# A change to a kernel

A Trainium2 kernel in raw Bass. Each change is traced through the code before it is run; then its result is given, and at the end why.

## The inputs

From the reference program:

~~~python
D_MODEL = 1024
BATCH = 1
SEQ = 256
DEPTH = 2
RMS_EPS = 1e-6
L2_EPS = 1e-6
NEG_INF = -1e30
DN_HEADS = 4
DN_HEAD_DIM = 128
DN_WIDTH = DN_HEADS * DN_HEAD_DIM
DN_CONV = 4
DN_CHUNK = 64
SC_GROUPS = 4
SC_WIDTH = SC_GROUPS * 128
SC_CONV = 3
SWA_Q_HEADS = 16
SWA_KV_HEADS = 2
SWA_HEAD_DIM = 64
SWA_WINDOW = 128
SWA_BLOCK = 128
FFN_DIM = 3584
N_EXPERTS = 8
TOP_K = 2
EXPERT_DIM = 3584
EVEN_IN_SIZES = (DN_WIDTH, DN_WIDTH, DN_WIDTH,
                 DN_WIDTH,
                 DN_HEADS, DN_HEADS,
                 SC_WIDTH, SC_WIDTH, SC_WIDTH)
EVEN_IN = sum(EVEN_IN_SIZES)
EVEN_MIX = DN_WIDTH + SC_WIDTH
ODD_IN_SIZES = (SWA_Q_HEADS * SWA_HEAD_DIM, SWA_KV_HEADS * SWA_HEAD_DIM, SWA_KV_HEADS * SWA_HEAD_DIM)
ODD_IN = sum(ODD_IN_SIZES)
ODD_MIX = SWA_Q_HEADS * SWA_HEAD_DIM
kernel_name = "hybrid_deltanet_shortconv_swa_moe"
_drawn_inputs = setup_inputs
def setup_inputs(seed: int = 0) -> dict:
    key = jax.random.key(seed)
    ks = iter(jax.random.split(key, 32))
    f32 = jnp.float32
    ne = (DEPTH + 1) // 2
    no = DEPTH // 2
    def dense(shape, fan_in):
        return jax.random.normal(next(ks), shape, f32) * (fan_in ** -0.5)
    def gain(shape):
        return 1.0 + 0.05 * jax.random.normal(next(ks), shape, f32)
    x = jax.random.normal(next(ks), (BATCH, SEQ, D_MODEL), f32)
    a_init = jax.random.uniform(next(ks), (ne, DN_HEADS), f32, 1.0, 16.0)
    dt = jnp.exp(jax.random.uniform(next(ks), (ne, DN_HEADS), f32,
                                    float(np.log(1e-3)), float(np.log(1e-1))))
    return {
        "x": x,
        "ev_norm1": gain((ne, D_MODEL)),
        "ev_w_in": dense((ne, D_MODEL, EVEN_IN), D_MODEL),
        "ev_conv_qkv": dense((ne, DN_CONV, 3 * DN_WIDTH), DN_CONV),
        "ev_a_log": jnp.log(a_init),
        "ev_dt_bias": dt + jnp.log(-jnp.expm1(-dt)),
        "ev_o_norm": gain((ne, DN_HEAD_DIM)),
        "ev_conv_sc": dense((ne, SC_CONV, SC_WIDTH), SC_CONV),
        "ev_w_out": dense((ne, EVEN_MIX, D_MODEL), EVEN_MIX),
        "ev_norm2": gain((ne, D_MODEL)),
        "ev_ffn_w1": dense((ne, D_MODEL, FFN_DIM), D_MODEL),
        "ev_ffn_w3": dense((ne, D_MODEL, FFN_DIM), D_MODEL),
        "ev_ffn_w2": dense((ne, FFN_DIM, D_MODEL), FFN_DIM),
        "od_norm1": gain((no, D_MODEL)),
        "od_w_in": dense((no, D_MODEL, ODD_IN), D_MODEL),
        "od_q_norm": gain((no, SWA_HEAD_DIM)),
        "od_k_norm": gain((no, SWA_HEAD_DIM)),
        "od_sinks": 0.5 * jax.random.normal(next(ks), (no, SWA_Q_HEADS), f32),
        "od_w_out": dense((no, ODD_MIX, D_MODEL), ODD_MIX),
        "od_norm2": gain((no, D_MODEL)),
        "od_router": dense((no, D_MODEL, N_EXPERTS), D_MODEL),
        "od_moe_w1": dense((no, N_EXPERTS, D_MODEL, EXPERT_DIM), D_MODEL),
        "od_moe_w3": dense((no, N_EXPERTS, D_MODEL, EXPERT_DIM), D_MODEL),
        "od_moe_w2": dense((no, N_EXPERTS, EXPERT_DIM, D_MODEL), EXPERT_DIM),
    }
def setup_inputs(seed=0):
    import zlib
    import numpy as np
    out = dict(_drawn_inputs(seed))
    spreads = {}
    factors = {'od_q_norm': 2.837, 'od_k_norm': 2.747, 'od_sinks': 16.594}
    for name, (base, spread) in spreads.items():
        noise = np.random.default_rng([zlib.crc32(name.encode()), seed]).standard_normal(out[name].shape)
        drawn = base * np.exp(spread * noise) if base else spread * noise
        out[name] = __import__('jax').numpy.asarray(drawn.astype(out[name].dtype))
    for name, factor in factors.items():
        out[name] = (out[name] * factor).astype(out[name].dtype)
    return out
~~~

## The kernel

This version passes the check below. Parts that the changes do not touch are left out, as marked.

~~~python
from contextlib import ExitStack
import numpy as np
import concourse.bass as bass
from concourse import mybir
F32 = mybir.dt.float32
F32R = mybir.dt.float32r
I32 = mybir.dt.int32
ALU = mybir.AluOpType
ACT = mybir.ActivationFunctionType
AX = mybir.AxisListType
P = 128
D = 1024
T = 256
TT = T // P
KD = D // P
H = 4
GW = 512
F = 3584
NF = F // GW
FC = GW // P
NE = 8
CAP = P
QH, KVH, HD = 16, 2, 64
GRP = QH // KVH
UNIT = KD * GW
HALF = UNIT // 2
NS = 3
EPS = 1e-6
NEG = -1e30
LEVELS = 7
U_Q, U_K, U_V, U_CG, U_XIN, U_BG, U_Z, U_OUT0, U_FFN = 0, 1, 2, 3, 4, 5, 6, 7, 9
U_IN1 = U_FFN + 3 * NF
U_OUT1 = U_IN1 + 3
U_ROUTER = U_OUT1 + 2
U_MOE = U_ROUTER + 1
U_PASS = 3 * NF * NE
# ... lines 37 to 59 left out
def build_program(nc, a, out):
    with ExitStack() as ctx:
# ... lines 62 to 102 left out
        Achunk = view(raw[0], TT * GW, TT, H, P)
        zs = ar(6180, H, T)
        ysc = ar(7204, H, T)
        cgx = ar(8228, H, 2 + T)
# ... lines 107 to 114 left out
        rr = sm(320, 2, TT, H)
# ... lines 116 to 139 left out
        convw, scw = sm(116, 3 * H, 4), sm(164, H, 3)
# ... lines 141 to 145 left out
        ps = [ctx.enter_context(nc.psum_tensor(f"ps{n}", [P, GW], F32)) for n in range(8)]
        H1, H3, TP, Y = ps[0:2], ps[2:4], ps[4:6], ps[6:8]
        def heads(t):
            return t[:, :].rearrange("p (h i) -> p h i", i=P)
        def pairs(t):
            return t[:, :].rearrange("p (k t) -> p k t", k=2)
        raw_full = sem("raw_full0 raw_full1 raw_full2")
        hi_ready, lo_ready, unit_used = sem("hi_ready lo_ready unit_used")
        dve_step, = sem("dve_step")
# ... lines 155 to 163 left out
            def link(ins):
                steps["dve"] += 1
                ins.then_inc(dve_step, 1)
                dve.wait_ge(dve_step, steps["dve"])
            return link
        def load(sp, u, s, dst, src):
            if not (isinstance(u, int) and u < NS):
                sp.wait_ge(lo_ready, 2 * (u - NS + 1))
            sp.dma_start(dst, src).then_inc(raw_full[s], 16)
        def split_hi(act, u, s, n, size=UNIT):
            act.wait_ge(raw_full[s], 16 * (n + 1))
            if not (isinstance(u, int) and u < NS):
                act.wait_ge(unit_used, u - NS + 1)
            for h in range(2):
                part = slice(h * size // 2, (h + 1) * size // 2)
                act.copy(whi[s][:, part], raw[s][:, part]).then_inc(hi_ready, 1)
        def split_lo(dve, u, s, size=UNIT, halves=(0, 1)):
            for h in halves:
                part = slice(h * size // 2, (h + 1) * size // 2)
                dve.wait_ge(hi_ready, 2 * u + h + 1)
                dve.tensor_tensor(wlo[s][:, part], raw[s][:, part], whi[s][:, part].bitcast(F32),
                                  ALU.subtract).then_inc(lo_ready, 1)
# ... lines 186 to 207 left out
        def act_norm(act, n, src, between=()):
# ... lines 209 to 211 left out
            act.activation(rs, ss, ACT.Sqrt).then_inc(n_rt, 1)
            for work in between:
                work()
            for b in range(4):
                act.wait_ge(hT_ps, 4 * n + b + 1)
                act.copy(hThi[:, 2 * b:2 * b + 2, :], pairs(ps[b])).then_inc(hThi_ready, 1)
        def dve_norm(dve, n, link, before=(), between=()):
# ... lines 219 to 221 left out
            dve.tensor_scalar(ss, ss, 1.0 / D, EPS, ALU.mult, ALU.add).then_inc(n_ms, 1)
# ... lines 223 to 267 left out
        def first_loads(sp, u0, w1, w3, order=(0, 1, 2)):
# ... lines 269 to 280 left out
        def act_silu(act, tiles, u, g):
            act.wait_ge(unit_used, u + 1)
# ... lines 283 to 286 left out
        def act_aT(act, g):
            act.wait_ge(aT_ps, g - 2 * NF + 1)
            act.copy(aThi[:, 0], heads(TP[0])).then_inc(aThi_ready, 1)
        def dve_gate(dve, tiles, u, g):
            dve.wait_ge(unit_used, u + 1)
# ... lines 292 to 294 left out
        def dve_aT(dve, g):
            dve.wait_ge(aThi_ready, g + 1)
            dve.tensor_tensor(aTlo[:, 0], heads(TP[0]), aThi[:, 0].bitcast(F32), ALU.subtract).then_inc(aTlo_ready, 1)
        def pe_up(pe, u, s, to):
            tokens_by_columns(pe, u, to[:, :], 0, s=s, left=(xghi, xglo)).then_inc(unit_used, 1)
        def pe_turn(pe, g):
            pe.wait_ge(a_ready, g + 1)
            for c in range(FC):
                ins = pe.transpose(TP[0][:, c * P:c * P + P], actf[:, 0, c * P:c * P + P], ident)
            ins.then_inc(aT_ps, 1)
# ... lines 305 to 321 left out
        PROJ = [ps[4:6], ps[6:8], ps[0:2]]
# ... lines 323 to 326 left out
        PAIR = [slice(0, 2), slice(2, 4)]
        NAT = [4, 5, 2, 3]
        BLOCKS = [(t, b) for t in range(TT) for b in range(2)]
        brow_taken, tap_ready = sem("brow_taken tap_ready")
        with nc.Block() as block:
            @block.sync
            def _(sp):
                sp.dma_start(xres[:, :, :], a["x"][0].rearrange("(t p) d -> p t d", p=P)).then_inc(x_in, 16)
                sp.dma_start(gain, a["ev_norm1"].to_broadcast([P, D])).then_inc(gain_in, 16)
                for u in range(U_FFN):
                    load(sp, u, u % NS, *even_unit(u))
                first_loads(sp, U_FFN, ffn_col(w1f), ffn_col(w3f), order=(1, 2, 0))
            @block.scalar
            def _(act):
# ... lines 341 to 351 left out
                def take(n, dst):
                    act.wait_ge(unit_used, n + 1)
                    for b in range(2):
                        act.copy(dst[:, PAIR[b], :], pairs(PROJ[BANKS[n]][b])).then_inc(proj_taken, 1)
# ... lines 356 to 361 left out
                for n in range(3):
                    take(n, conv_in[n][:, :, 3:3 + T])
                    act.wait_ge(proj_taken, 2 * n + 2)
# ... lines 365 to 368 left out
                take(3, cgx[:, :, 2:2 + T])
                hi_u(act, U_Z)
                for n, x in enumerate((Q, K)):
                    act.wait_ge(conv_done, n + 1)
                    act.activation(x, x, ACT.Silu).then_inc(silu_done, 1)
                for n, x in enumerate((Q, K)):
                    act.wait_ge(silu_done, n + 1)
# ... lines 376 to 388 stand in the diff
                act.wait_ge(unit_used, 7)
                for b in range(2):
                    act.activation(zs[:, PAIR[b], :], pairs(PROJ[2][b]), ACT.Silu).then_inc(proj_taken, 1)
                for t, b in BLOCKS:
                    act.wait_ge(tri_init, 2 * t + b + 1)
                    act.copy(Tm[t][:, PAIR[b]], heads(ps[4 + 2 * t + b])[:, PAIR[0]]).then_inc(T_ready, 1)
                for n in range(1, LEVELS):
                    for t, b in BLOCKS:
                        act.wait_ge(m1_ps, 4 * (n - 1) + 2 * t + b + 1)
                        act.copy(M1[t][:, PAIR[b]], heads(ps[2 * t + b])[:, PAIR[0]]).then_inc(m1_ready, 1)
                act.wait_ge(u_ps, 1)
                act.copy(Vn[:, 0], heads(ps[0])).then_inc(u_ready, 1)
                act.wait_ge(u_ps, 3)
                act.copy(wT, heads(ps[2])).then_inc(u_ready, 1)
                act.wait_ge(s1_ps, 1)
                act.copy(S1, heads(ps[3])).then_inc(s1_ready, 1)
                for t in range(TT):
# ... lines 406 to 408 left out
                    act.activation(om[:, t, :], om[:, t, :], ACT.Sqrt).then_inc(o_rt, 1)
                act.wait_ge(row_ps, 6)
                act.dma_start(xres[:, :, :], a["x"][0].rearrange("(t p) d -> p t d", p=P)).then_inc(x_again, 16)
                act.wait_ge(mix_ready, 2)
                for n, x in enumerate((Q, ysc)):
# ... lines 414 to 419 left out
            def _(dve):
# ... lines 421 to 423 left out
                dve.memset(cgx[:, :, 0:2], 0.0).then_inc(pads, 1)
# ... lines 425 to 445 left out
                for n in range(8, 0, -1):
                    link(dve.scalar_tensor_tensor(t6, t6, 1.0 / (2 * n + 1), t5, ALU.add, ALU.mult))
                link(dve.scalar_tensor_tensor(t6, t6, 1.0, t4, ALU.add, ALU.mult))
                link(dve.tensor_scalar(pre, pre, 0.0, None, ALU.max))
                link(dve.scalar_tensor_tensor(t6, t6, 2.0, pre, ALU.mult, ALU.add))
                link(dve.scalar_tensor_tensor(gdec, t6, -1.0, over_heads(alog, TT), ALU.mult, ALU.mult))
                link(dve.tensor_scalar(eb, eb, 1.0, None, ALU.add))
# ... lines 453 to 461 left out
                def conv(dst, src, w, taps):
                    if taps == 3:
                        for c in range(H):
                            dve.tensor_scalar(dst[:, c, :], src[:, c, 0:T], w[:, c, 0:1], None, ALU.mult).then_inc(dve_step, 1)
                        steps["dve"] += H
                        dve.wait_ge(dve_step, steps["dve"])
                    for j in range(1, taps):
                        for c in range(H):
                            ins = dve.scalar_tensor_tensor(dst[:, c, :], src[:, c, j:j + T], w[:, c, j:j + 1],
                                                           dst[:, c, :], ALU.mult, ALU.add)
                            if j < taps - 1:
                                ins.then_inc(dve_step, 1)
                        if j < taps - 1:
                            steps["dve"] += H
                            dve.wait_ge(dve_step, steps["dve"])
                    return ins
                for n, x in enumerate((Q, K, V)):
                    dve.wait_ge(tap_ready, H * n + H)
                    conv(x, conv_in[n], convw[:, H * n:H * n + H], 4).then_inc(conv_done, 1)
                    if n < 2:
                        lo_u(dve, U_XIN + n)
                dve.wait_ge(proj_taken, 8)
                dve.wait_ge(unit_used, 5)
                for b in range(2):
# ... lines 486 to 491 stand in the diff
                    link(dve.tensor_tensor(attnT[:, t], heads(ps[2 + t]), along(Gc[:, t, :], P), ALU.subtract))
# ... lines 493 to 509 stand in the diff
                link(dve.tensor_tensor(kd, kd, rk[:, 0, :], ALU.mult))
                link(dve.tensor_scalar(so, rq, float(P) ** -0.5, None, ALU.mult))
                link(dve.tensor_tensor(so2, so, so, ALU.mult))
                link(dve.tensor_scalar(so2, so2, 1.0 / P, None, ALU.mult))
                for t in range(TT):
# ... lines 515 to 531 stand in the diff
                    return dve.tensor_tensor(Aoff[t][:, PAIR[b]], Achunk[:, t, PAIR[b]], over_heads(lev[:, n], 2),
                                             ALU.mult)
                for t in range(TT):
                    dve.wait_ge(kk_ps, 2 * t + 1)
                    link(dve.tensor_tensor(Achunk[:, t], heads(ps[NAT[2 * t]]), Achunk[:, t], ALU.mult))
                    for b in range(2):
                        link(off(0, t, b))
                        dve.tensor_tensor(Bm[t][:, PAIR[b]], over_heads(ident, 2), Aoff[t][:, PAIR[b]],
                                          ALU.subtract).then_inc(B_ready, 1)
                for t in range(TT):
                    dve.wait_ge(kk_ps, 2 * t + 2)
                    dve.tensor_tensor(attnT[:, t], heads(ps[NAT[2 * t + 1]]), attnT[:, t], ALU.mult).then_inc(kk_taken, 1)
# ... lines 544 to 546 left out
                dve.wait_ge(eG_ready, 1)
                dve.tensor_tensor(Q[:, :, P:T], Q[:, :, P:T], eG, ALU.mult).then_inc(qdec_ready, 1)
                for n in range(1, LEVELS):
# ... lines 550 to 553 left out
                    if 2 <= n <= 5:
                        u = U_OUT0 + n // 4
                        split_lo(dve, u, u % NS, halves=(n % 2,))
                    for t, b in BLOCKS:
                        j = 4 * (n - 1) + 2 * t + b
                        dve.wait_ge(upd_ps, j + 1)
                        if n < LEVELS - 1:
                            dve.wait_ge(T_ready, j + 1)
                            dve.tensor_tensor(Tm[t][:, PAIR[b]], Tm[t][:, PAIR[b]], heads(ps[4 + 2 * t + b])[:, PAIR[0]],
                                              ALU.subtract).then_inc(T_ready, 1)
                        dve.wait_ge(B_ready, j + 1)
                        dve.tensor_tensor(Bm[t][:, PAIR[b]], Bm[t][:, PAIR[b]], heads(ps[4 + 2 * t + b])[:, PAIR[1]],
                                          ALU.subtract).then_inc(B_ready, 1)
                dve.wait_ge(u_ps, 2)
                link(dve.tensor_copy(Vn[:, 1], heads(ps[1])))
                dve.wait_ge(ws_ps, 1)
                dve.tensor_tensor(Vn[:, 1], Vn[:, 1], heads(ps[5]), ALU.subtract).then_inc(vnew_ready, 1)
                dve.wait_ge(proj_taken, 14)
                for t in range(TT):
                    dve.wait_ge(o_ssq, t + 1)
                    link(dve.tensor_tensor(om[:, t, :], ps[7][:, t * H:t * H + H], so2[:, t, :], ALU.mult))
                    dve.tensor_scalar(om[:, t, :], om[:, t, :], EPS, None, ALU.add).then_inc(o_ms, 1)
                    x = Q[:, :, t * P:t * P + P]
                    link(dve.scalar_tensor_tensor(x, heads(O[t]), onorm, zs[:, :, t * P:t * P + P], ALU.mult, ALU.mult))
# ... lines 578 to 581 left out
                for t in range(TT):
                    dve.wait_ge(row_ps, 5 + t)
                    x = Q[:, :, t * P:t * P + P]
                    dve.tensor_tensor(x, x, heads(ps[t]), ALU.mult).then_inc(mix_ready, 1)
                for n, x in enumerate((Q, ysc)):
# ... lines 587 to 591 left out
                for n in range(4):
# ... lines 593 to 595 left out
                    dve.wait_ge((out_ps, unit_used)[t], (h + 1, U_OUT0 + h + 1)[t])
                    x = xres[:, t, h * GW:h * GW + GW]
                    dve.tensor_tensor(x, x, ps[n][:, :], ALU.add).then_inc(out_added, 1)
            @block.tensor
            def _(pe):
# ... lines 601 to 605 left out
                for k in range(KD):
                    ins = product(pe, ps[1][0:2 * H, 0:T], wh[:, k], wl[:, k], hThi[:, k, :], hTlo[:, k, :],
                                  k == 0, k == KD - 1)
                ins.then_inc(ab_done, 1)
# ... lines 610 to 616 stand in the diff
                        ch = slice(c * P, c * P + P)
                        to = pairs(PROJ[BANKS[n]][c // 2])[:, c % 2, :]
                        for k in range(KD):
                            ins = product(pe, to, wh[:, k, ch], wl[:, k, ch], hThi[:, k, :], hTlo[:, k, :],
                                          k == 0, k == KD - 1)
                    ins.then_inc(unit_used, 1)
                def rows(n0, bank):
                    for n in range(TT):
                        pe.wait_ge(row_ready, n0 + n + 1)
                        pe.matmul(ps[bank + n][:, :], ones, rowbuf[n].rearrange("p h i -> p (h i)"), start=True,
                                  stop=True).then_inc(row_ps, 1)
                project(0)
# ... lines 629 to 633 left out
                project(1)
# ... lines 635 to 638 left out
                for n in range(2, 5):
                    project(n)
                    if n == 3:
                        rows(0, 2)
# ... lines 643 to 645 left out
                        for h in range(H):
                            at = 64 + (n * TT + t) * H + h
                            ins = pe.matmul(ps[0][:, at:at + 1], sq[n][:, h, t * P:t * P + P], ones[:, 0:1],
                                            start=True, stop=True)
# ... lines 650 to 663 stand in the diff
                    tok = slice(t * P, t * P + P)
                    for h in range(H):
# ... lines 666 to 673 stand in the diff
                    for h in range(2):
                        ins = pe.transpose(heads(ps[4 + 2 * t + b])[:, h, :], Bm[t][:, 2 * b + h], ident)
                    ins.then_inc(tri_init, 1)
                pe.wait_ge(proj_taken, 14)
                for n in range(1, LEVELS):
                    for t, b in BLOCKS:
# ... lines 680 to 682 left out
                        for h in range(2):
                            ins = pe.matmul(heads(ps[2 * t + b])[:, h, :], Aoff[t][:, 2 * b + h], Tm[t][:, 2 * b + h],
                                            start=True, stop=True)
                        ins.then_inc(m1_ps, 1)
                    for t, b in BLOCKS:
# ... lines 688 to 690 left out
                        if n < LEVELS - 1:
                            for h in range(2):
                                pe.matmul(heads(ps[4 + 2 * t + b])[:, h, :], Bm[t][:, 2 * b + h], M1[t][:, 2 * b + h],
                                          start=True, stop=True)
                        for h in range(2):
                            ins = pe.matmul(heads(ps[4 + 2 * t + b])[:, 2 + h, :], M1[t][:, 2 * b + h], Bm[t][:, 2 * b + h],
                                            start=True, stop=True)
                        ins.then_inc(upd_ps, 1)
                for t in range(TT):
                    pe.wait_ge(B_ready, 4 * (LEVELS - 1) + 2 * t + 2)
                    for h in range(H):
                        ins = pe.matmul(heads(ps[t])[:, h, :], Bm[t][:, h], Vn[:, t, h], start=True, stop=True)
                    ins.then_inc(u_ps, 1)
                for h in range(H):
                    ins = pe.matmul(heads(ps[2])[:, h, :], KN[:, 1, h], Bm[1][:, h], start=True, stop=True)
                ins.then_inc(u_ps, 1)
                pe.wait_ge(u_ready, 1)
                for h in range(H):
                    ins = pe.matmul(heads(ps[3])[:, h, :], KN[:, 0, h], Vn[:, 0, h], start=True, stop=True)
                ins.then_inc(s1_ps, 1)
                for h in range(H):
                    ins = pe.matmul(heads(O[0])[:, h, :], Vn[:, 0, h], attnT[:, 0, h], start=True, stop=True)
# ... lines 713 to 715 left out
                for h in range(H):
                    ins = pe.matmul(heads(ps[5])[:, h, :], wT[:, h], S1[:, h], start=True, stop=True)
# ... lines 718 to 732 left out
                for h in range(2):
                    u = U_OUT0 + h
                    for t in range(TT):
                        ins = tokens_by_columns(pe, u, ps[2 * h + t][:, :], t)
                        ins.then_inc((out_ps, unit_used)[t], 1)
        with nc.Block() as block:
# ... lines 739 to 751 left out
            def _(act):
                act_norm(act, 1, (out_added, 4))
                act_silu(act, TT, u0, 0)
                def round_gated(i):
                    act.wait_ge(unit_used, u0 + 3 * i + 2)
# ... lines 757 to 759 left out
                with act.Fori(1, NF) as i:
                    w1, w3, w2 = unit_of(i)
# ... lines 762 to 774 left out
            def _(dve):
                link = linker(dve)
                dve_norm(dve, 1, link)
                def add_y(i, part):
                    for n in part:
# ... lines 780 to 782 left out
                        else:
                            dve.wait_ge(unit_used, down_unit(i) + 1)
# ... lines 785 to 787 left out
                        dve.tensor_tensor(x, x, Y4[n][:, :], ALU.add).then_inc(y_added, 1)
# ... lines 789 to 799 left out
                def step(i, last):
                    w1, w3, w2 = unit_of(i)
                    split_lo(dve, w3, 0)
                    split_gated(i - 1)
                    split_lo(dve, w2, 1)
                    split_lo(dve, w1 + 3, 2)
                    gate(i, w3)
                    if last:
                        split_gated(i)
                    add_y(i - 1, range(4))
# ... lines 810 to 820 left out
            def _(pe):
                pe_norm(pe, 1)
                def up(u, s, to, fresh=None):
# ... lines 824 to 833 left out
                    ins.then_inc(unit_used, 1)
                def down_step(i, s):
# ... lines 836 to 839 left out
                    for n in range(4):
# ... lines 841 to 847 left out
                        ins.then_inc(y_done if n < 3 else unit_used, 1)
                up(u0, 0, H1, fresh=1)
                up(u0 + 1, 1, H3)
                def step(i):
                    w1, w3, w2 = unit_of(i)
                    pe.wait_ge(sil_ready, 2 * i)
                    up(w1, 2, H1)
                    pe.wait_ge(a_ready, 2 * i)
                    up(w3, 0, H3)
                    down_step(i - 1, 1)
# ... lines 858 to 872 left out
        with nc.Block() as block:
# ... lines 874 to 879 left out
            def _(act):
# ... lines 881 to 883 left out
                def take_turned(b):
                    act.wait_ge(qT_ps, b + 2)
                    act.copy(qT[:, 2 * b:2 * b + 2, :], pairs(ps[QBANK[b]])).then_inc(qT_ready, 1)
                for c, (col, n, hs) in enumerate(GROUPS):
                    for t in range(TT):
                        if t == 0:
                            act.wait_ge(qkv_ps, c + 1)
                        else:
                            act.wait_ge(unit_used, U_IN1 + c + 1)
# ... lines 893 to 900 left out
                    act.activation(hrs[:, :, hs], hss[:, :, hs], ACT.Sqrt).then_inc(h_rt, 1)
# ... lines 902 to 920 left out
                for b in range(4):
                    act.wait_ge(aoT_ps, b + 1)
                    act.copy(hThi[:, 2 * b:2 * b + 2, :], pairs(ps[b])).then_inc(aoT_hi, 1)
# ... lines 924 to 927 left out
            def _(dve):
# ... lines 929 to 931 left out
                for c, (col, n, hs) in enumerate(GROUPS):
                    if c == 1:
                        dve.wait_ge(qT_ps, 1)
                        dve.tensor_copy(kT, pairs(ps[6])).then_inc(kT_ready, 1)
                    for t in range(TT):
                        dve.wait_ge(h_sq, TT * c + t + 1)
                        dve.tensor_reduce(hss[:, t, hs], hsq[:, t, hs], AX.X, ALU.add).then_inc(dve_step, 1)
                    steps["dve"] += TT
                    dve.wait_ge(dve_step, steps["dve"])
                    dve.tensor_scalar(hss[:, :, hs], hss[:, :, hs], 1.0 / HD, EPS, ALU.mult, ALU.add).then_inc(h_ms, 1)
# ... lines 942 to 1012 left out
                for n in range(4):
# ... lines 1014 to 1016 left out
                    dve.wait_ge((out_ps, unit_used)[t], (3 + h, U_OUT1 + h + 1)[t])
                    x = xres[:, t, h * GW:h * GW + GW]
                    dve.tensor_tensor(x, x, ps[4 + n][:, :], ALU.add).then_inc(out_added, 1)
            @block.tensor
            def _(pe):
# ... lines 1022 to 1028 left out
                for c, (col, n, hs) in enumerate(GROUPS):
                    for t in range(TT):
                        ins = tokens_by_columns(pe, U_IN1 + c, ps[2 * c + t][:, 0:n], t, n=n, fresh=None if c else 2)
                        ins.then_inc((qkv_ps, unit_used)[t], 1)
# ... lines 1033 to 1044 left out
                def scores(j):
# ... lines 1046 to 1048 left out
                    for h in range(4):
                        hh = 4 * g + h
                        rows = slice(HD * (hh % 2), HD * (hh % 2) + HD)
# ... lines 1052 to 1095 left out
                for h in range(2):
                    for t in range(TT):
                        ins = tokens_by_columns(pe, U_OUT1 + h, ps[4 + 2 * h + t][:, :], t)
                        ins.then_inc((out_ps, unit_used)[t], 1)
# ... lines 1100 to 1112 left out
        with nc.Block() as block:
# ... lines 1114 to 1121 left out
            def tiles(q, e, i):
                return G0 + NF * NE * q + NF * e + i
            @block.sync
            def _(sp):
                def moe_loads(q):
                    def step(e, i, w1):
                        _, u, _ = units(q, e, i)
                        load(sp, u, 0, band(raw[0], KD, GW), moe_col(w3m, e)(i))
                        load(sp, u + 1, 1, band(raw[1], FC, D), moe_down(e)(i - 1))
                        if w1 is not None:
                            load(sp, u + 2, 2, band(raw[2], KD, GW), w1)
# ... lines 1133 to 1161 left out
            def _(act):
# ... lines 1163 to 1165 left out
                def gathered(n):
                    act.wait_ge(xg_ps, n + 1)
                    for b in range(2):
                        act.copy(xghi[:, 4 * b:4 * b + 4, :], heads(GATHER[b])).then_inc(xghi_ready, 1)
                def expert_out(q, e):
                    act.wait_ge(unit_used, down_unit(q, e) + 1)
                    for h in range(2):
                        act.copy(yhi[:, 4 * h:4 * h + 4, :], heads(Y[h])).then_inc(yhi_ready, 1)
                def step(q, e, i, before_w3=None, before_aT=None, split_w1=True):
                    n0 = uses(q, e)
                    w1, w3, w2 = units(q, e, i)
                    if split_w1:
                        split_hi(act, w1, 2, n0 + i - 1)
                    if before_w3:
                        before_w3()
                    split_hi(act, w3, 0, n0 + i)
                    if before_aT:
                        before_aT()
                    act_aT(act, tiles(q, e, i - 1))
                    split_hi(act, w2, 1, n0 + i)
                    act_silu(act, 1, w1, tiles(q, e, i))
                def next_input(q, e):
                    act.wait_ge(unit_used, units(q, e, NF - 1)[1] + 1)
                    gathered(NE * q + e + 1)
                def expert(q, e):
                    first = isinstance(e, int) and e == 0
# ... lines 1192 to 1215 left out
            def _(dve):
# ... lines 1217 to 1221 left out
                dve.wait_ge(unit_used, U_ROUTER + 1)
# ... lines 1223 to 1248 left out
                link(dve.tensor_tensor(gates[:, :, 0:NE], gate, tmp, ALU.add))
# ... lines 1250 to 1252 left out
                link(dve.scalar_tensor_tensor(tmp, rank, 1.0, chosen, ALU.add, ALU.mult))
                link(dve.tensor_scalar(slot_of[:, :, 0:NE], tmp, -1.0, None, ALU.add))
                link(dve.tensor_reduce(cnt[:, 0:1], ps[6][:, 32:32 + NE], AX.X, ALU.max))
                dve.tensor_scalar(flag[0:1, 0:1], cnt[0:1, 0:1], float(CAP), None, ALU.is_gt).then_inc(flag_ready, 1)
                def select(q, e, n):
# ... lines 1258 to 1261 left out
                    for t in range(TT):
                        dve.tensor_scalar(slots_of(t), iota, float(CAP * q), rcol[:, t:t + 1], ALU.add,
# ... lines 1264 to 1267 left out
                def gathered(n):
                    for b in range(2):
                        dve.wait_ge(xghi_ready, 2 * n + b + 1)
                        dve.tensor_tensor(xglo[:, 4 * b:4 * b + 4, :], heads(GATHER[b]),
# ... lines 1272 to 1275 left out
                def expert_out(n):
                    for h in range(2):
                        dve.wait_ge(yhi_ready, 2 * n + h + 1)
                        dve.tensor_tensor(ylo[:, 4 * h:4 * h + 4, :], heads(Y[h]),
                                          yhi[:, 4 * h:4 * h + 4, :].bitcast(F32), ALU.subtract).then_inc(ylo_ready, 1)
                def scattered(e, n, part):
                    if part[0] == 0:
                        dve.tensor_copy(gcol, gates[:, :, bass.ds(e, 1)].rearrange("p t n -> p (t n)")).then_inc(gcol_ready, 1)
                        dve.wait_ge(gcol_ready, n + 1)
                    for j in part:
                        t, h = divmod(j, 2)
                        dve.wait_ge(sc_done, 4 * n + j + 1)
                        x = xres[:, t, h * GW:h * GW + GW]
                        dve.scalar_tensor_tensor(x, SCATTER[j][:, :], gcol[:, t:t + 1], x, ALU.mult,
                                                 ALU.add).then_inc(sc_added, 1)
                    if part[-1] == 3:
                        dve.wait_ge(sc_added, 4 * n + 4)
                def step(q, e, i, first=None, scat=None, after_gate=None):
                    w1, w3, w2 = units(q, e, i)
                    split_lo(dve, w3, 0)
                    if first:
                        first()
                    dve_aT(dve, tiles(q, e, i - 1))
                    split_lo(dve, w2, 1)
                    split_lo(dve, w2 + 1, 2)
                    if scat:
                        scat((0, 1))
                    dve_gate(dve, 1, w3, tiles(q, e, i))
                    if scat:
                        scat((2, 3))
                    if after_gate:
                        after_gate()
                def expert(q, e):
                    n = NE * q + e
                    first, last = (isinstance(e, int) and e == x for x in (0, NE - 1))
                    def slots():
                        turned(n)
                        if not last:
                            select(q, e + 1, n + 1)
                    step(q, e, 1, first=None if first else lambda: expert_out(n - 1),
                         scat=None if first else lambda part: scattered(e - 1, n - 1, part), after_gate=slots)
                    with dve.Fori(2, NF - 1) as i:
                        step(q, e, i)
                    step(q, e, NF - 1, after_gate=None if last else lambda: gathered(n + 1))
                    if not last:
                        step(q, e, NF)
                def moe(q):
                    n0 = NE * q
                    if q:
                        dve.wait_ge(out_sent, 16)
                    select(q, 0, n0)
                    for n in range(NS) if q else (2,):
                        split_lo(dve, U_MOE + U_PASS * q + n, n)
                    gathered(n0)
                    dve_gate(dve, 1, U_MOE + U_PASS * q + 1, tiles(q, 0, 0))
                    expert(q, 0)
                    with dve.Fori(1, NE - 1) as e:
                        expert(q, e)
                    expert(q, NE - 1)
                    dve_aT(dve, tiles(q, NE, -1))
                    expert_out(n0 + NE - 1)
# ... lines 1337 to 1344 left out
            def _(pe):
                pe_norm(pe, 3)
                s = U_ROUTER % NS
# ... lines 1348 to 1354 left out
                ins.then_inc(unit_used, 1)
# ... lines 1356 to 1367 left out
                def gather(n):
                    pe.wait_ge(sel_ready, 2 * n + 2)
                    for k in range(KD):
                        for t in range(TT):
                            ins = pe.matmul(heads(GATHER[k // 4])[:, k % 4, :], xn[:, t, k * P:k * P + P],
# ... lines 1373 to 1378 left out
                def down_product(g, u, s, first, last):
                    pe.wait_ge(aTlo_ready, g + 1)
                    pe.wait_ge(lo_ready, 2 * u + 2)
                    for h in range(2):
                        ins = down(pe, Y[h][:, :], s, h, first, last)
                    ins.then_inc(unit_used, 1)
                def scatter(n, part):
                    if part[0] == 0:
                        pe.wait_ge(ylo_ready, 2 * n + 2)
                        pe.wait_ge(PT_ready, n + 1)
                    for j in part:
                        t, h = divmod(j, 2)
                        if j >= 2:
                            pe.wait_ge(sc_added, 4 * n + j - 1)
                        to = SCATTER[j][:, :]
                        pe.matmul(to, PT[:, t, :], yhi[:, 4 * h:4 * h + 4, :], start=True, stop=False)
                        pe.matmul(to, PT[:, t, :], ylo[:, 4 * h:4 * h + 4, :], start=False, stop=True).then_inc(sc_done, 1)
                def step(q, e, i, scat=None, gath=None, start=False, stop=False):
                    w1, w3, w2 = units(q, e, i)
                    pe.wait_ge(sil_ready, tiles(q, e, i))
                    pe_up(pe, w1, 2, H1[0])
                    if scat:
                        scat((0, 1))
                    pe_up(pe, w3, 0, H3[0])
                    if gath:
                        gath()
                    down_product(tiles(q, e, i - 1), w2, 1, start, stop)
                    if scat:
                        scat((2, 3))
                    pe_turn(pe, tiles(q, e, i))
                def expert(q, e):
                    n = NE * q + e
                    first, last = (isinstance(e, int) and e == x for x in (0, NE - 1))
                    step(q, e, 1, scat=None if first else lambda part: scatter(n - 1, part), start=True)
                    turn_slots(n)
                    step(q, e, 2, gath=None if last else lambda: gather(n + 1))
                    with pe.Fori(3, NF) as i:
                        step(q, e, i)
                    if not last:
                        pe.wait_ge(xglo_ready, 2 * n + 4)
                        step(q, e, NF, stop=True)
                def moe(q):
                    n0 = NE * q
                    u = U_MOE + U_PASS * q
                    gather(n0)
                    pe.wait_ge(xglo_ready, 2 * n0 + 2)
                    pe_up(pe, u, 0, H1[0])
                    pe_up(pe, u + 1, 1, H3[0])
                    pe_turn(pe, tiles(q, 0, 0))
                    expert(q, 0)
                    with pe.Fori(1, NE - 1) as e:
                        expert(q, e)
                    expert(q, NE - 1)
                    down_product(tiles(q, NE, -1), down_unit(q, NE - 1), 2, False, True)
                    scatter(n0 + NE - 1, (0, 1, 2, 3))
                moe(0)
# ... lines 1435 to 1462 left out
~~~

## The check

Each version is built for the chip and then run in the instruction-level simulator with its race detector on. The run must end, and the outputs must be finite and agree with the reference within bounds. A version can fail by a data race, a semaphore race, a deadlock, NaN or inf, wrong values, a read of memory that it has not written, or a refusal by the build. The simulator fills memory that was never written with NaN and refuses most reads of bytes that still belong to an earlier tile.

## Change 1, to the kernel above

~~~diff
--- before.py
+++ after.py
@@ -376,13 +376,13 @@
                     act.activation(sq[n], x, ACT.Square).then_inc(l2_sq, 1)
                 act.wait_ge(conv_done, 3)
                 act.activation(V, V, ACT.Silu).then_inc(silu_done, 1)
+                act.wait_ge(l2_ms, 1)
+                act.activation(rr, rr, ACT.Sqrt).then_inc(l2_rt, 1)
                 for t in range(TT):
                     act.wait_ge(diff_ready, t + 1)
                     act.activation(attnT[:, t], attnT[:, t], ACT.Exp).then_inc(dec_exp, 1)
                 act.activation(kd, kd, ACT.Exp).then_inc(dec_exp, 1)
                 act.activation(kg, Gc[:, 1, :], ACT.Exp).then_inc(dec_exp, 1)
-                act.wait_ge(l2_ms, 1)
-                act.activation(rr, rr, ACT.Sqrt).then_inc(l2_rt, 1)
                 act.activation(eG, heads(ps[3]), ACT.Exp).then_inc(eG_ready, 1)
                 for u in (U_OUT0, U_OUT0 + 1):
                     hi_u(act, u)
@@ -486,6 +486,9 @@
                     x = cgx[:, PAIR[b], 2:2 + T]
                     dve.tensor_tensor(x, x, pairs(PROJ[0][b]), ALU.mult).then_inc(proj_taken, 1)
                 lo_u(dve, U_Z)
+                dve.wait_ge(l2_ps, 1)
+                dve.tensor_scalar(rr, ps[0][:, 64:64 + 4 * H].rearrange("p (a t h) -> p a t h", a=2, t=TT), EPS, None,
+                                  ALU.add).then_inc(l2_ms, 1)
                 dve.wait_ge(lo_ready, 2 * U_Z + 2)
                 for t in range(TT):
                     dve.wait_ge(row_ps, t + 1)
@@ -493,17 +496,18 @@
                     if t == 0:
                         link(dve.tensor_tensor(kd, heads(ps[2])[:, :, P - 1], Gc[:, 0, :], ALU.subtract))
                     dve.tensor_scalar(attnT[:, t], attnT[:, t], 0.0, None, ALU.min).then_inc(diff_ready, 1)
-                dve.wait_ge(l2_ps, 1)
-                dve.tensor_scalar(rr, ps[0][:, 64:64 + 4 * H].rearrange("p (a t h) -> p a t h", a=2, t=TT), EPS, None,
-                                  ALU.add).then_inc(l2_ms, 1)
-                dve.wait_ge(proj_taken, 10)
-                link(conv(ysc, cgx, scw, 3))
                 dve.wait_ge(l2_rt, 1)
                 link(dve.reciprocal(rr, rr))
                 rq, rk = rr[:, 0], rr[:, 1]
                 link(dve.tensor_tensor(bk, beta, rk, ALU.mult))
                 for t in range(TT):
                     row(t, bk[:, t, :], ident)
+                dve.wait_ge(proj_taken, 10)
+                link(conv(ysc, cgx, scw, 3))
+                dve.wait_ge(unit_used, 6)
+                for b in range(2):
+                    x = ysc[:, PAIR[b], :]
+                    dve.tensor_tensor(x, x, pairs(PROJ[1][b]), ALU.mult).then_inc(proj_taken, 1)
                 dve.wait_ge(dec_exp, 4)
                 link(dve.tensor_tensor(kg, kg, beta[:, 1, :], ALU.mult))
                 link(dve.tensor_tensor(kg, kg, rk[:, 1, :], ALU.mult))
@@ -515,17 +519,13 @@
                     link(dve.tensor_tensor(attnT[:, t], attnT[:, t], over_heads(upper), ALU.mult))
                     link(dve.tensor_tensor(attnT[:, t], attnT[:, t], along(rk[:, t, :], P), ALU.mult))
                     link(dve.tensor_tensor(Achunk[:, t], attnT[:, t], over_heads(strict), ALU.mult))
-                dve.wait_ge(unit_used, 6)
-                for b in range(2):
-                    x = ysc[:, PAIR[b], :]
-                    dve.tensor_tensor(x, x, pairs(PROJ[1][b]), ALU.mult).then_inc(proj_taken, 1)
-                for t in range(TT):
-                    dve.wait_ge(row_ps, 3 + t)
-                    dve.tensor_tensor(Achunk[:, t], heads(ps[t]), Achunk[:, t], ALU.mult).then_inc(brow_taken, 1)
                 for n, (dst, scale) in enumerate(((KN[:, 0], kd), (KN[:, 1], kg), (Vn[:, 0], beta[:, 0, :]),
                                                   (Vn[:, 1], beta[:, 1, :]))):
                     dve.wait_ge(nat_ps, n + 1)
                     dve.tensor_tensor(dst, heads(ps[NAT[n]]), along(scale, P), ALU.mult).then_inc(nat_ready, 1)
+                for t in range(TT):
+                    dve.wait_ge(row_ps, 3 + t)
+                    dve.tensor_tensor(Achunk[:, t], heads(ps[6 + t]), Achunk[:, t], ALU.mult).then_inc(brow_taken, 1)
                 dve.wait_ge(brow_taken, 2)
                 dve.wait_ge(lev_in, 16)
                 def off(n, t, b):
@@ -610,7 +610,7 @@
                 def project(n):
                     u = n
                     if n >= 2:
-                        pe.wait_ge(proj_taken, 2 * (n - 1) if n < U_Z else 2 * n)
+                        pe.wait_ge(proj_taken, 2 * (n - 1))
                     wh, wl = band(whi[u % NS], KD, GW), band(wlo[u % NS], KD, GW)
                     pe.wait_ge(lo_ready, 2 * u + 2)
                     for c in range(H):
@@ -650,14 +650,17 @@
                 ins.then_inc(l2_ps, 1)
                 project(5)
                 pe.wait_ge(proj_taken, 10)
-                pe.wait_ge(eG_ready, 1)
                 pe.wait_ge(silu_done, 3)
                 for n in range(4):
+                    if n == 3:
+                        pe.wait_ge(eG_ready, 1)
                     t = n % 2
                     for h in range(H):
                         ins = pe.transpose(heads(ps[NAT[n]])[:, h, :], (K, V)[n // 2][:, h, t * P:t * P + P], ident)
                     ins.then_inc(nat_ps, 1)
-                rows(2, 0)
+                pe.wait_ge(l2_ms, 1)
+                project(6)
+                rows(2, 6)
                 for n in range(4):
                     pe.wait_ge(nat_ready, n + 1)
                     t = n // 2
@@ -666,8 +669,6 @@
                         ins = pe.matmul(heads(ps[NAT[n]])[:, h, :], K[:, h, tok], (K, Q)[n % 2][:, h, tok],
                                         start=True, stop=True)
                     ins.then_inc(kk_ps, 1)
-                pe.wait_ge(brow_taken, 2)
-                project(6)
                 pe.wait_ge(kk_taken, 2)
                 for t, b in BLOCKS:
                     pe.wait_ge(B_ready, 2 * t + b + 1)
~~~

### Trace

1. The diff, in order.
 - ACT: the `l2_ms` wait and the Sqrt of `rr` move ahead of the `diff_ready` loop and the Exps.
 - DVE: the `l2_ps` wait and the `rr` read of `ps[0]` move ahead of the `row_ps` loop.
 - DVE: `conv(ysc, ...)` moves behind the two `row(...)` calls. The `unit_used` 6 wait and the multiply by `PROJ[1]` follow it.
 - DVE: the `brow_taken` multiplies move behind the four `nat_ps` steps and read `ps[6 + t]` instead of `ps[t]`.
 - PE `project`: for n = 6 the `proj_taken` threshold drops from 12 to 10.
 - PE: the `eG_ready` wait moves from before the transposes to n == 3. An `l2_ms` wait, `project(6)` and `rows(2, 6)` follow. The `brow_taken` 2 wait and the old `project(6)` go.

2. Does the earlier Sqrt close a cycle? ACT waits `l2_ms` 1. DVE raises it after `l2_ps` 1, which PE raises before `project(5)`. DVE needs no `dec_exp` or `l2_rt` before that, so the chain ends. ACT then waits `diff_ready`, which DVE raises before its own `l2_rt` wait. There is no cycle here.

3. Does DVE against PE deadlock over nat? DVE waits `nat_ps` 4. PE's n = 3 needs `eG_ready`, which follows the four `dec_exp` increments, all fed by DVE work placed before its nat loop. `rows(2, 6)` needs `row_ready` 4, issued by DVE even before conv. `kk` needs `nat_ready`, raised by DVE before it waits `row_ps` 3. All of these end.

4. `project(6)` writes `PROJ[2]`, which is ps[0:2]. The l2 sums in ps[0] columns 64 to 79 are read by DVE before `l2_ms`, and PE waits for `l2_ms` 1. ACT reads the new product after `unit_used` 7. The rows no longer use these banks, so the lost `brow_taken` wait is not needed for ps[0:2].

5. Is the count in `proj_taken` still meaningful? ACT's Silu of `zs` may now add its two increments before DVE's pair for unit 5. The remaining later waits ask for 14, the full total, and the waits for 10 come before any `zs` increment can exist. That semaphore holds.

6. Which banks do the transposes write? NAT = [4, 5, 2, 3], so n = 0 and 1 write ps[4] and ps[5], freed by `proj_taken` 10. n = 2 writes ps[2]; n = 3 writes ps[3]. Who still reads ps[2]? DVE, in `tensor_tensor(attnT[:, t], heads(ps[2 + t]), ...)` at t = 0 and `link(dve.tensor_tensor(kd, heads(ps[2])[:, :, P - 1], ...))`. These hold the row sums from `rows(0, 2)`.

7. What orders n = 2 after those reads? Formerly `eG_ready` 1 did: it follows `dec_exp`, hence `diff_ready`, hence both reads. Now `eG_ready` is waited only at n == 3. At n = 2 PE has passed `project(5)` (lo_ready 12), `proj_taken` 10 and `silu_done` 3. The tenth `proj_taken` is raised by DVE before `lo_u(dve, U_Z)`, the l2 read and the ps[2] reads. `silu_done` 3 is raised by ACT after `conv_done` 3, earlier still. None of the three implies the ps[2] reads. A PE write and a DVE read of one bank are unordered. The Trainium skill's PSUM page says two engines on one bank × quadrant collide without arbitration, and a semaphore has to keep them apart. n = 3 is covered, for both DVE's t = 1 read and ACT's eG read.

8. Is `rows(2, 6)` ordered after the reads of ps[6] and ps[7]? Unit 5 lands in `PROJ[1]` = ps[6:8], read by DVE in `dve.tensor_tensor(x, x, pairs(PROJ[1][b]), ALU.mult).then_inc(proj_taken, 1)`, increments 11 and 12. PE before the rows asks for `proj_taken` 10, `silu_done` 3, `lo_ready` 14, `l2_ms` 1, `eG_ready` 1 and `row_ready` 3 and 4. DVE calls `row` twice before conv and before this multiply, so `row_ready` 4 does not cover it. `lo_ready` 14 is earlier too. The old threshold 12 is gone. The length of `project(6)` makes an overlap unlikely in time, but gives no order. This is a second missing edge.

9. Later uses of ps[6:8]: `tri_init` transposes wait `kk_taken` 2, raised by DVE after both `brow_taken` reads. That closes.

10. Operands: `heads(ps[6 + t])` is one PSUM input with an SBUF second input, legal for DVE. The omitted bodies of `row` and `hi_u` are called before the reads in question and cannot supply an edge from those later reads.

11. Ranking: the ps[2] overwrite by the n = 2 transpose comes first in program order, then ps[6:8] by `rows(2, 6)`. Both are missing write-after-read edges on every schedule, while wrong values would only be a consequence. The forecast is a data race in PSUM reported by the detector.

Verdict before the run: it fails with a data race (chance of passing: 4 in 100).

### Result

The version failed with a data race.

~~~text
PsumBankConflict: PSUM bank conflict (core 0): PE WRITE(ps2) and the earlier DVE READ(ps2) both use PSUM bank 2, partitions 0-31, and nothing orders them: the earlier instruction is DVE instruction #95 and engine PE is only synchronized with DVE instructions through #90.
Prior Instruction I-435 : DVE TensorTensor wait:S[dve_step]>=48 out=[dt.float32@small_set+96:[[480, 128], [1, 4]]] in=[dt.float32@ps2_set+127:[[512, 128], [128, 4]], dt.float32@small_set+40:[[480, 128], [1, 4]]] op=AluOpType.subtract  update:S[dve_step]++1
Current Instruction I-1425 :  PE Matmult out=[dt.float32@ps2_set:[[512, 128], [1, 128]]] in=[dt.float32@cst_set:[[640, 128], [1, 128]], dt.float32@arena_set+2048:[[10304, 128], [1, 128]]] start_tensor_calc=True stop_tensor_calc=True is_transpose=True tile_size=(128, 128) tile_position=(0, 0) 
~~~

## Trying a fix

Step 7 found this fault: PE I-1425, the n = 2 transpose of V into ps2, is ordered only through DVE #90, while the `kd` read is #95. Waiting for `eG_ready` at n == 2 supplies the edge. Step 8's second gap needs `proj_taken` 14 before `rows(2, 6)`, since 12 there could be filled by ACT's `zs` pair.

~~~diff
--- before.py
+++ after.py
@@ -653,5 +653,5 @@
                 pe.wait_ge(silu_done, 3)
                 for n in range(4):
-                    if n == 3:
+                    if n == 2:
                         pe.wait_ge(eG_ready, 1)
                     t = n % 2
@@ -661,4 +661,5 @@
                 pe.wait_ge(l2_ms, 1)
                 project(6)
+                pe.wait_ge(proj_taken, 14)
                 rows(2, 6)
                 for n in range(4):
~~~

`eG_ready` follows `diff_ready` 2 and so every read of ps2 and ps3. The count 14 needs DVE's pair for unit 5 as well as ACT's `zs` pair, and neither depends on the second rows, so no cycle arises. `project(6)` still starts at 10. What remains is the earlier write of `zs`, which might share bytes with a buffer in a left-out line, and the now unordered increments 11 to 14. Both look minor. Chance of passing: 82 in 100.

The patched version passed the check.

The run confirms the two edits together, on the simulator and not on a chip; neither was run alone, so the second gap is not proven.

The patch cures the reported fault with more order than needed. The n == 2 transposes write only ps[2], whose two DVE reads both come before `diff_ready` 1, but now they also wait for DVE's t = 1 step and for ACT's `eG`. The rows also wait for ACT's `zs` pair, which reads other banks.

## Why change 1 failed

The deciding rule comes from the message and from the Trainium skill's PSUM page, "PSUM — Partial Sum Buffer": accesses by two engines to one bank × quadrant need an ordering semaphore.

Before the change `eG_ready` 1, waited for ahead of all the transposes, protected DVE's reads of ps[2], and `project(6)` waited for `proj_taken` 12 where it now waits for 10. A chip could be harmed: the page says that nothing arbitrates, that a collision is an error and that colliding reads mostly return wrong data. An early overwrite would also corrupt `kd`.

The trace in hindsight. The forecast was right. Step 7 decided it.

Step 5 is false in "the waits for 10 come before any `zs` increment can exist". DVE's wait for 10 before `conv` may run after them. The true order is that the count reaches 10 before any `zs` increment, because PE waits for 10 before `project(6)`; that wait is therefore harmless.

Step 8's second fault agrees with the code but was not run alone. Its numbering of DVE's pair as "increments 11 and 12" is not fixed after the change, because ACT's `zs` pair may come first, as step 5 says; the missing edge does not depend on it. The patched version does not have it: `pe.wait_ge(proj_taken, 14)` stands between `project(6)` and the rows, and 14 counts DVE's pair whichever engine adds its pair first.

Step 10 is false in "are called before the reads in question": DVE calls `row(t, bk[:, t, :], ident)` after its reads of ps[2]. Its conclusion still holds for the n == 2 transpose, because PE waits for `row_ready` 3 and 4 only in `rows(2, 6)`, behind that transpose.

To carry over. When a wait ahead of writes to PSUM banks is moved later, lowered or removed, list for each write the earlier accesses to its bank and quadrants by other engines, and name for each access a remaining wait that, directly or through a chain, cannot pass before that access is done.
